# A change to a kernel

A Trainium2 kernel in Tile. Each change is traced through the code before it is run; then its result is given, and at the end why.

## The inputs

From the reference program:

~~~python
D_MODEL = 1024
BATCH = 1
SEQ = 512
DEPTH = 1
GRID_W = 64
CTX_LEN = 256
MIX_W = D_MODEL
GDN_W = MIX_W // 2
GDN_DK = 128
GDN_DV = 128
GDN_HEADS = GDN_W // GDN_DV
SSM_W = MIX_W - GDN_W
SSM_HEADDIM = 64
SSM_HEADS = SSM_W // SSM_HEADDIM
SSM_GROUPS = 2
SSM_STATE = 128
SHORT_CONV = 3
CHUNK = 64
D_FF = ((8 * D_MODEL // 3 + 127) // 128) * 128
FFN_CONV = 3
EPS = 1e-6
GDN_SPLITS = (GDN_HEADS * GDN_DK, GDN_HEADS * GDN_DK, GDN_HEADS * GDN_DV, GDN_W, 2 * GDN_HEADS, 2 * GDN_HEADS)
SSM_SPLITS = (SSM_W, SSM_W, SSM_GROUPS * SSM_STATE, SSM_GROUPS * SSM_STATE, 2 * SSM_HEADS)
IN_DIM = sum(GDN_SPLITS) + sum(SSM_SPLITS)
GDN_CONV_CH = 2 * GDN_HEADS * GDN_DK + GDN_HEADS * GDN_DV
SSM_CONV_CH = SSM_W + 2 * SSM_GROUPS * SSM_STATE
DEPTH_2 = 2
Q_BLOCK = 128
N_A = DEPTH_2 // 2
N_B = DEPTH_2 - N_A
ALPHA = (2.0 * DEPTH_2) ** 0.25
BETA = (8.0 * DEPTH_2) ** -0.25
A_HEAD_DIM = 64
A_HEADS = D_MODEL // A_HEAD_DIM
LORA_W = 64
LORA_A = 64
LORA_G = 128
def setup_inputs(seed=0):
    out = dict(first_inputs(seed))
    for name, value in second_inputs(seed + 1).items():
        if name != "x":
            out[name + "_2"] = value
    return out
def setup_inputs(seed=0):
    import zlib
    import numpy as np
    out = dict(_drawn_inputs(seed))
    spreads = {}
    factors = {'ctx': 3.745,
     'c_ctx': 5.155,
     'b_ada': 3.844,
     'norm1_g': 2.746,
     'gdn_norm_g': 6.624,
     'ssm_conv_b': 7.277,
     'ssm_D': 35.432,
     'ssm_norm_g': 4.793,
     'norm2_g': 3.63,
     'ffn_conv_b': 8.0,
     'a_w1_2': 8.0,
     'a_w2_2': 8.0,
     'a_a0_2': 7.003,
     'a_k_k_2': 19.452,
     'a_k_a_2': 5.488,
     'a_lnx_g_2': 5.904,
     'a_lnx_b_2': 8.0,
     'b_subln_g_2': 5.179}
    for name, (base, spread) in spreads.items():
        noise = np.random.default_rng([zlib.crc32(name.encode()), seed]).standard_normal(out[name].shape)
        drawn = base * np.exp(spread * noise) if base else spread * noise
        out[name] = jnp.asarray(drawn.astype(out[name].dtype))
    for name, factor in factors.items():
        out[name] = (out[name] * factor).astype(out[name].dtype)
    return out
~~~

## The kernel

This version passes the check below. Parts that the changes do not touch are left out, as marked.

~~~python
import math
from contextlib import contextmanager
import numpy as np
import concourse.bass as bass
from concourse import mybir
F32 = mybir.dt.float32
F32R = mybir.dt.float32r
AF = mybir.ActivationFunctionType
ALU = mybir.AluOpType
AX = mybir.AxisListType
PSUM = bass.MemoryType.PSUM
DRAM = bass.MemoryType.DRAM
L = 512
LC = 256
# ... lines 15 to 18 left out
EXP_M05 = math.exp(-0.5)
HALF = (slice(0, 64), slice(64, 128))
# ... lines 21 to 74 left out
def _pack(i):
# ... lines 76 to 116 left out
    vec = {
# ... lines 118 to 125 left out
        "mu": _cm(i["a_mu_2"][0]), "w0": _cm(i["a_w0_2"][0]), "a0": _cm(i["a_a0_2"][0]),
        "k_k": _cm(i["a_k_k_2"][0]), "k_a": _cm(i["a_k_a_2"][0]), "r_k": _cm(i["a_r_k_2"][0].reshape(-1)),
        "lxg": _cm(i["a_lnx_g_2"][0]), "lxb": _cm(i["a_lnx_b_2"][0]),
# ... lines 129 to 133 left out
def weave(*streams):
    done, parked = {}, []
    heap = [(0.0, i, g) for i, g in enumerate(streams)]
    while heap:
        heap.sort(key=lambda e: e[:2])
        t, i, g = heap.pop(0)
        try:
            y = next(g)
        except StopIteration:
            continue
        if isinstance(y, str):
            done[y] = t
            heap.append((t, i, g))
            back = [e for e in parked if all(n in done for n in e[3])]
            parked = [e for e in parked if e not in back]
            heap += [(max([e[0]] + [done[n] for n in e[3]]), e[1], e[2]) for e in back]
        elif isinstance(y, tuple):
            if all(n in done for n in y):
                heap.append((max([t] + [done[n] for n in y]), i, g))
            else:
                parked.append((t, i, g, y))
# ... lines 155 to 166 stand in the diff
        self.n += 1
        kw = {"bufs": 1, "reuse_waits": "tile"}
        with self.tc.tile_pool(name=f"phase{self.n}", **kw) as p:
            self.pools.append((p, bufs))
            if banks:
                assert sum(banks.values()) <= 8
                with self.tc.tile_pool(name=f"banks{self.n}", space=PSUM, **kw) as self.ps:
                    self.banks = banks
                    yield
            else:
                yield
            self.pools.pop()
    def tile(self, tag, shape=(128, L), dt=F32):
        self.n += 1
        pool, bufs = next((p, b[tag]) for p, b in reversed(self.pools) if tag in b)
        return pool.tile(list(shape), dt, tag=tag, name=f"{tag}_{self.n}", bufs=bufs)
    def keep(self, name, shape, dt=F32):
        self.n += 1
        return self.pk.tile(list(shape), dt, tag=name, name=f"{name}_{self.n}", bufs=1)
    def scratch(self, name, shape, bufs=1):
        self.n += 1
        return self.pd.tile(list(shape), F32, tag=name, name=f"{name}_{self.n}", bufs=bufs)
    def bank(self, tag="mm"):
        self.n += 1
        return self.ps.tile([128, 512], F32, tag=tag, name=f"{tag}_{self.n}", bufs=self.banks[tag])
    def C(self, k, lo=0, hi=None):
        o, w = self.coff[k]
        return self.cst[:, o + lo:o + (w if hi is None else hi)]
    def V(self, k, lo=0, n=None):
        o, w = self.voff[k]
        return self.vec[:, o + lo:o + (w if n is None else lo + n)]
# ... lines 198 to 200 left out
    def spend(self, engine, out, least, rate):
        n = 1
        for k in out.shape[1:]:
            n *= k
        self.cost[engine] += least + n / rate
    def mm(self, out, l, r, **kw):
        full = l.dtype == F32R and r.shape[-1] >= 256
        self.spend("pe", out, 0.0, 2400.0 if full else 600.0 if l.shape[-1] > 64 else 790.0)
        self.nc.tensor.matmul(out, l, r, **kw)
# ... lines 210 to 212 left out
    def act(self, out, in_, f=AF.Identity, **kw):
        self.spend("act", out, 0.2, 1400.0)
        self.nc.scalar.activation(out, in_, f, **kw)
    def round(self, out, in_):
        self.spend("act", out, 0.2, 1400.0)
        self.nc.scalar.copy(out, in_)
    def copy(self, out, in_):
        self.spend("dve", out, 0.06, 960.0)
        self.nc.vector.tensor_copy(out, in_)
    def tt(self, out, a, b, op):
        self.spend("dve", out, 0.06, 960.0)
        self.nc.vector.tensor_tensor(out, a, b, op=op)
    def stt(self, out, a, s, b, op0, op1):
        self.spend("dve", out, 0.06, 960.0)
        self.nc.vector.scalar_tensor_tensor(out, a, s, b, op0, op1)
    def ts(self, out, a, s1, op0, s2=None, op1=None):
        self.spend("dve", out, 0.06, 960.0)
        if op1 is None:
            self.nc.vector.tensor_scalar(out, a, s1, None, op0)
        else:
            self.nc.vector.tensor_scalar(out, a, s1, s2, op0, op1)
    def recip(self, out, in_):
        self.nc.vector.reciprocal(out, in_)
    def unit(self, src, kt=8, view=None):
        nc = self.nc
        raw = self.tile("wr", (128, 1024))
        hi, lo = self.tile("wh", (128, 1024), F32R), self.tile("wl", (128, 1024), F32R)
        n = kt * 128
        nc.sync.dma_start(raw[:, :n], src.rearrange("p k m -> p (k m)"))
        self.round(hi[:, :n], raw[:, :n])
        self.tt(lo[:, :n], raw[:, :n], hi[:, :n].bitcast(F32), ALU.subtract)
        m = view or 128
        return hi.rearrange("p (k m) -> p k m", m=m), lo.rearrange("p (k m) -> p k m", m=m)
    def split(self, src, tag, n=L):
        hi, lo = self.tile(tag, (128, n), F32R), self.tile(tag, (128, n), F32R)
        self.round(hi, src)
        self.tt(lo, src, hi.bitcast(F32), ALU.subtract)
        return hi, lo
    def mm3(self, ps, wh, wl, ah, al, first, last):
        mm = self.mm
        mm(ps, wh, ah, start=first, stop=False)
        mm(ps, wh, al, start=False, stop=False)
        mm(ps, wl, ah, start=False, stop=last)
    def gemm(self, ps, w, acts, kt=8):
        hi, lo = w
        for k in range(kt):
            self.mm3(ps, hi[:, k, :], lo[:, k, :], acts[k][0], acts[k][1], k == 0, k == kt - 1)
    def add_square(self, acc, x, first, n=L):
# ... lines 261 to 263 left out
            s = self.tile("se", (128, n))
# ... lines 265 to 267 left out
        ps = self.bank("l2")
# ... lines 269 to 271 left out
        self.act(r, r, AF.Exp, scale=-0.5)
        return r
    def modulated(self, x, rstd, gs, sh, hi, lo, n=L):
        t = self.tile("ct", (128, n))
        self.stt(t, x, gs, rstd, ALU.mult, ALU.mult)
        self.act(hi, t, bias=sh)
# ... lines 278 to 280 left out
        e = self.tile("se", (128, n))
        self.act(e, x, AF.Exp, scale=-1.0)
        self.sigmoid_tail(e)
        self.tt(out, x, e, ALU.mult)
    def sigmoid_tail(self, e):
        self.ts(e, e, 1.0, ALU.add, 1e19, ALU.min)
        self.act(e, e, AF.Ln)
        self.act(e, e, AF.Exp, scale=-1.0)
# ... lines 289 to 361 left out
        rc = self.rstd_of(sc, LC)
# ... lines 363 to 377 left out
                w = self.tile("wl", (128, 1024))
# ... lines 379 to 417 left out
        self.S, self.mix = {}, []
# ... lines 419 to 424 left out
        order = [("small", 0)]
# ... lines 426 to 429 left out
        for nm, i in order:
# ... lines 431 to 440 left out
        tag, bk = (("sA", "pA"), ("hx", "mm"))[h0]
# ... lines 442 to 453 left out
    def project(self, nm, i):
        w = self.unit(self.a["w_in"][self.COLS[nm] + i])
        for which, acts, n in (("c", self.hc, LC), ("x", self.hx, L)):
# ... lines 457 to 464 left out
                o = self.tile("ct")
# ... lines 466 to 469 left out
            else:
                if which == "c":
                    if i % 2 == 0:
                        self.pair[nm, i // 2] = self.tile("x", (128, 2, LC))
# ... lines 474 to 476 left out
                t = self.tile("ct", (128, n))
# ... lines 478 to 498 left out
        ps = self.bank("l2")[:, :n]
        self.mm(ps, self.C("ones"), t, start=True, stop=True)
        self.act(t, ps, AF.Ln, bias=self.C("val", 0, 1))
        self.act(t, t, AF.Exp, scale=-0.5)
        self.stt(o, o, scale, t, ALU.mult, ALU.mult)
    def row_scalars(self, which, n):
# ... lines 505 to 507 left out
        t, sp, val, gcum = (self.tile("sA", (64, n)) for _ in range(4))
# ... lines 509 to 513 left out
        self.act(t, t, AF.Ln, bias=1.0)
# ... lines 515 to 529 left out
        for off, cs in ((0, 64), (64, 128)):
            for d in range(2):
                g = gcum[32 * d:32 * d + 32].rearrange("p (c i) -> p c i", i=cs)
                last = g[:, :, cs - 1:cs] if d == 0 else g[:, :, 0:1]
# ... lines 534 to 537 left out
        tk = self.tile("AB", (128, nb, 2, 128))
# ... lines 539 to 549 left out
        gb, ke, kd, sb, xd = (self.keep(nm + which, (128, 2, h, nb)) for nm, h in
                              (("gbias", 4), ("kesc", 4), ("kdsc", 4), ("sbias", 8), ("xsc", 8)))
        for d in range(2):
            self.tt(gb[:, d], v[:, 0, 1, d, 4:8], v[:, 0, 0, d, 0:4], ALU.subtract)
            self.tt(kd[:, d], v[:, 0, 1, d, 4:8], v[:, 1, 0, d, 0:4], ALU.add)
            self.tt(sb[:, d], v[:, 0, 1, d, 8:16], v[:, 0, 0, d, 8:16], ALU.subtract)
            self.tt(xd[:, d], v[:, 0, 1, d, 8:16], v[:, 1, 1, d, 8:16], ALU.add)
            self.act(ke[:, d], v[:, 0, 0, d, 0:4], AF.Exp)
        self.act(kd, kd, AF.Exp)
        self.act(xd, xd, AF.Exp)
        self.rows[which] = {"rh": rh, "gb": gb, "ke": ke, "kd": kd, "sb": sb, "xd": xd}
# ... lines 561 to 565 left out
    def inverse(self, src, masks, dirs, tag, bk, out=None):
        nc = self.nc
        nb = 8
        flat = lambda a: a.rearrange("p b i -> p (b i)")
        def mask(k):
            return self.C(k).unsqueeze(1).to_broadcast([128, nb, 64])
        D, off = (self.tile(tag, (128, nb, 64)) for _ in range(2))
        self.tt(D, src, mask(masks[0]), ALU.mult)
        comp, U16, pr = (self.tile("small", (128, nb, 16)) for _ in range(3))
        nc.vector.tensor_reduce(comp, D.rearrange("p b (r i) -> p b i r", r=4), AX.X, ALU.add)
        AB = self.broadcast_rows(flat(comp))
        self.copy(U16, self.C("d16").unsqueeze(1).to_broadcast([128, nb, 16]))
        self.tt(off, src, mask(masks[1]), ALU.mult)
        yield 5.0
        for j in range(15):
            yield 0.4
            for lo, hi, d in dirs:
                jj = j if d == 0 else 15 - j
                a, z = (jj + 1, 16) if d == 0 else (0, jj)
# ... lines 585 to 590 stand in the diff
        nc.vector.transpose(flat(T), flat(D))
        yield 1.5
        def prod(l, r):
            ps = self.bank(bk)
            for b in range(nb):
                for s in HALF:
                    w = l(b, s)
                    k = s if w.shape[0] == 64 else slice(0, 128)
                    self.mm(ps[s, b * 64:(b + 1) * 64], w, r[k, b, :], start=True, stop=True)
            return ps.rearrange("p (b i) -> p b i", i=64)
        ps = prod(lambda b, s: off[s, b], T)
        FT = [self.tile(tag, (128, 4, 2, 64)) for _ in range(2)]
        for i, f in enumerate(FT):
            for h, s in enumerate(HALF):
                nc.gpsimd.memset(f[HALF[1 - h], :, h], 0.0)
                self.act(f[s, :, h], ps[s, 4 * i:4 * i + 4], AF.Copy)
        yield 2.0
        W = D
        for step in range(3):
            ps = prod(lambda b, s: FT[b // 4][:, b % 4, HALF.index(s)], W)
            if step == 2 and out:
                for i, o in enumerate(out):
                    bs = slice(4 * i, 4 * i + 4)
                    for s in HALF:
                        self.tt(o[s, :, s], D[s, bs], ps[s, bs], ALU.add)
            else:
                W = (off, T, off)[step]
                self.tt(W, D, ps, ALU.add)
            yield 2.0
        return W
    def broadcast_rows(self, comp):
        nc = self.nc
        sd = self.scratch("invs", (128, 128), bufs=6)
        nc.sync.dma_start(sd, comp)
        AB = [self.tile("AB", (128, 8, 128)) for _ in range(2)]
# ... lines 626 to 629 left out
    def gdn_prep(self, which, heads, tag, bk):
# ... lines 631 to 637 left out
        R = self.rows[which]
        mm, ident = self.mm, self.C("ident")
# ... lines 640 to 668 left out
            g1 = self.tile("st", (128, 8))
# ... lines 670 to 695 left out
        def scaled(nm, d):
# ... lines 697 to 701 left out
        for d in range(2):
            pw, pu = self.bank(bk), self.bank(bk)
# ... lines 704 to 717 left out
    def gdn_chain(self, which, heads, tag, bk):
        nc, S = self.nc, self.S
        x, h0 = which == "x", heads[0]
        nbh = 4 // len(heads)
        mm = self.mm
# ... lines 723 to 725 left out
        for step in range(nch):
            for i, h in enumerate(heads):
                for d in range(2):
# ... lines 729 to 731 left out
                    W, Q = HALF[c], HALF[1 - c]
# ... lines 733 to 741 left out
                        vn = self.tile("vn", (128, 128))
# ... lines 743 to 748 left out
                        s1 = self.tile("S", (128, 128))
# ... lines 750 to 767 left out
        ms = self.tile("st", (128, 4))
        for b in range(4):
            sq = self.tile("vn", (128, 128))
            self.act(sq, o[:, b], AF.Square, accum_out=ms[:, b:b + 1])
        self.act(ms, ms, AF.Ln, scale=1.0 / 128, bias=self.C("val", 0, 1))
        self.act(ms, ms, AF.Exp, scale=-0.5)
        for b in range(4):
            self.act(o[:, b], o[:, b], AF.Copy, scale=ms[:, b:b + 1])
        ps = self.bank("l2")
        for b in range(4):
            self.tr(ps[:, b * 128:(b + 1) * 128], o[:, b, :], self.C("ident"))
        z = self.tile("ct")
# ... lines 780 to 786 left out
        R = self.rows[which]
        mm, ident = self.mm, self.C("ident")
        if x:
            xtok = [t[:, i] for t in (self.tile("wr", (128, 2, 512)) for _ in range(2)) for i in range(2)]
            bt = self.tile("wl", (128, 2, 2, 2, 128))
            btok = [bt[:, 0], bt[:, 1]]
            hs = [t[:, i] for t in (self.tile(w, (128, 2, 512)) for w in ("wh", "wh", "wl")) for i in range(2)]
# ... lines 794 to 847 left out
    def ssd_out(self, H):
        nc = self.nc
        R = self.rows["x"]
        mm = self.mm
# ... lines 852 to 861 left out
        acc, self.Y = self.tile("acc"), []
        for t in range(4):
# ... lines 864 to 872 left out
                    e = self.tile("se", (128, 4, 128))
# ... lines 874 to 885 left out
            for d in range(2):
                pe = self.bank("l2")
                r = 32 * d + 8 + 2 * t
                sp = self.tile("vn", (128, 2, 64), F32R)
# ... lines 890 to 893 left out
                po = self.bank("l2")
# ... lines 895 to 899 left out
            z = self.tile("ct")
# ... lines 901 to 907 left out
        ps = self.bank("l2")
        self.mm(ps, self.C("ones"), self.yacc, start=True, stop=True)
        r = self.tile("lt")
        self.act(r, ps, AF.Ln, scale=1.0 / 512, bias=self.C("val", 0, 1))
        self.act(r, r, AF.Exp, scale=-0.5)
# ... lines 913 to 935 left out
    def conv_glu(self):
# ... lines 937 to 942 left out
        for f0, nf in ((0, 8), (8, 8), (16, 6)):
            hid = []
            for f in range(f0, f0 + nf):
# ... lines 946 to 948 left out
                t = self.tile("ct")
# ... lines 950 to 952 left out
                pu = self.bank()
# ... lines 954 to 969 left out
    def conv2d(self, t, ps, f):
        tv = t.rearrange("p (y x) -> p y x", x=64)
        pv = ps.rearrange("p (y x) -> p y x", x=64)
        w = lambda dy, dx: self.V("fcw", 22 * (3 * (dy + 1) + dx + 1) + f, 1)
        self.act(t, ps, AF.Identity, scale=w(0, 0), bias=self.V("fcb", f, 1))
        for dy in (-1, 0, 1):
            for dx in (-1, 0, 1):
                if dy or dx:
                    y0, y1, x0, x1 = max(0, -dy), 8 - max(0, dy), max(0, -dx), 64 - max(0, dx)
                    o = tv[:, y0:y1, x0:x1]
                    self.stt(o, pv[:, y0 + dy:y1 + dy, x0 + dx:x1 + dx], w(dy, dx), o, ALU.mult, ALU.add)
    def add_stats(self, m, x):
        if m == 0:
            self.s1, self.acc = self.tile("s1"), self.tile("acc")
            self.copy(self.s1, x)
# ... lines 985 to 987 left out
    def layer_norm(self, l):
        mm, ones = self.mm, self.C("ones")
        p1, p2 = self.bank("l2"), self.bank("l2")
        mm(p1, ones, self.s1, start=True, stop=True)
        mm(p2, ones, self.acc, start=True, stop=True)
        mean, r, sq = (self.tile("lt") for _ in range(3))
        self.act(mean, p1, AF.Copy, scale=1.0 / 1024)
        self.act(sq, p1, AF.Square, scale=1.0 / 1024)
        self.stt(r, p2, 1.0 / 1024, sq, ALU.mult, ALU.subtract)
        self.ts(r, r, 0.0, ALU.max)
        self.act(r, r, AF.Ln, bias=self.C("val", 1, 2))
        self.act(r, r, AF.Exp, scale=-0.5)
        self.tt(mean, mean, r, ALU.mult)
        for k in range(8):
            x = self.x[k]
            self.tt(x, x, r, ALU.mult)
            self.tt(x, x, mean, ALU.subtract)
            self.act(x, x, AF.Identity, scale=self.V("lng", 8 * l + k, 1), bias=self.V("lnb", 8 * l + k, 1))
    def rwkv(self):
        self.rc = self.keep("rc", (128, 24))
# ... lines 1008 to 1150 stand in the diff
            ps = self.bank()
            self.gemm(ps, u, acts)
            x = self.x[m]
            if xd is not None:
                x = self.tile("ct")
                self.nc.scalar.dma_start(x, xd[m])
# ... lines 1157 to 1288 stand in the diff
    def mlp_body(self, l):
        acts = [self.split(self.x[k], "a") for k in range(8)]
        for g in range(4):
            hid = []
            for f in range(8 * g, 8 * g + 8):
                w = self.unit(self.a["w_m1"][l, f])
                ps = self.bank()
                self.gemm(ps, w, acts)
                t = self.tile("ct")
                self.act(t, ps, AF.Relu)
                hi, lo = self.tile("h", dt=F32R), self.tile("h", dt=F32R)
                self.act(hi, t, AF.Square)
                self.tt(t, t, t, ALU.mult)
                self.tt(lo, t, hi.bitcast(F32), ALU.subtract)
                hid.append((hi, lo))
            for m in range(8):
                w = self.unit(self.a["w_m2"][l, m, :, 8 * g:8 * g + 8, :])
                ps = self.bank()
                self.gemm(ps, w, hid)
                self.stt(self.x[m], self.x[m], ALPHA if g == 0 else 1.0, ps, ALU.mult, ALU.add)
# ... lines 1309 to 1319 left out
    def attention(self):
        with self.phase({"mm": 2, "pv": 2, "l2": 2, "at": 2}, a=16, vt=8, kq=6, e=6, aT=3, AB=1, w2=2, ct=3, se=3, lt=3):
            self.attention_body()
    def attention_body(self):
        nc = self.nc
        mm, ident = self.mm, self.C("ident")
        bt = self.tile("AB", (32, 2, 640))
# ... lines 1327 to 1341 left out
        spill = self.scratch("spx2", (8, 128, 512))
# ... lines 1343 to 1349 left out
            tmp = self.tile("ct")
# ... lines 1351 to 1357 left out
        outs = []
        for t in range(8):
            if t % 4 == 0:
                bias = self.tile("AB", (128, 4, 512))
# ... lines 1362 to 1372 left out
        outs = [self.split(o, "a") for o in outs]
# ... lines 1374 to 1379 left out
        l = self.tile("w2", (128, 256))
        d = self.a["lam"]
        nc.scalar.dma_start(l, bass.AP(tensor=d.tensor, offset=d.offset, ap=[[0, 128], [1, 256]]))
        p = self.tile("w2", (128, 2, 64))
        lv = l.rearrange("p (a b i) -> p a b i", a=2, b=2)
        self.tt(p, lv[:, :, 0, :], lv[:, :, 1, :], ALU.mult)
        s = self.tile("st", (128, 2))
# ... lines 1387 to 1391 left out
    def attend(self, t, k, q, bias, vt, nlam, g1):
        nc = self.nc
        mm, ident = self.mm, self.C("ident")
        po = self.bank("pv")
        for b in range(4):
            n = 128 * (b + 1)
            p, w = [], []
            for s in HALF:
# ... lines 1400 to 1402 left out
                st = self.tile("st", (128, 4))
# ... lines 1404 to 1420 left out
        ms = self.tile("st", (128, 4))
        for b in range(4):
            sq = self.tile("vn", (128, 128))
            self.act(sq, pv[:, b], AF.Square, accum_out=ms[:, b:b + 1])
        self.act(ms, ms, AF.Ln, scale=1.0 / 128, bias=self.C("val", 1, 2))
        self.act(ms, ms, AF.Exp, scale=-0.5)
        y = self.tile("ct", (128, 4, 128))
        self.tt(y, pv, ms.unsqueeze(2).to_broadcast([128, 4, 128]), ALU.mult)
        ps = self.bank("at")
# ... lines 1430 to 1432 left out
        self.act(o, ps, AF.Copy, scale=g1)
# ... lines 1434 to 1446 left out
~~~

## The check

Each version is built for the chip and then run in the instruction-level simulator with its race detector on. The run must end, and the outputs must be finite and agree with the reference within bounds. A version can fail by a data race, a semaphore race, a deadlock, NaN or inf, wrong values, a read of memory that it has not written, or a refusal by the build. The simulator fills memory that was never written with NaN and refuses most reads of bytes that still belong to an earlier tile. Tile gives a tile its slot at its first write; tiles of one tag take their slots in the order in which the code first writes them, while other ready work may be reordered; a deadlock over slots is found when the kernel is built.

## Change 1, to the kernel above

~~~diff
--- before.py
+++ after.py
@@ -155,12 +155,45 @@
         else:
             heap.append((t + y, i, g))
     assert not parked, [e[3] for e in parked]
+def schedule(cost, *streams):
+    done, parked = set(), []
+    clock = dict.fromkeys(cost, 0.0)
+    live = [(0.0, i, g) for i, g in enumerate(streams)]
+    end = 0.0
+    while live or parked:
+        back = [e for e in parked if e[3]()]
+        parked = [e for e in parked if e not in back]
+        live += [(max(e[0], end), e[1], e[2]) for e in back]
+        now = clock["pe"]
+        late = [e for e in live if e[0] <= now]
+        e = min(late, key=lambda e: (e[1] == 0, e[0], e[1])) if late else min(live, key=lambda e: e[:2])
+        live.remove(e)
+        t, i, g = e
+        start = end = max(now, t)
+        before = dict(cost)
+        try:
+            y = next(g)
+        except StopIteration:
+            y = None
+        for k in cost:
+            if cost[k] > before[k]:
+                clock[k] = max(clock[k], start) + cost[k] - before[k]
+                end = max(end, clock[k])
+        if isinstance(y, str):
+            done.add(y)
+            live.append((end, i, g))
+        elif isinstance(y, tuple):
+            parked.append((end, i, g, lambda y=y: all(n in done for n in y)))
+        elif callable(y):
+            parked.append((end, i, g, y))
+        elif y is not None:
+            live.append((end + y, i, g))
 class Net:
     PERM = {"x": 8, "acc": 1, "s1": 1, "wr": 2, "wl": 2, "wh": 2, "small": 6, "vn": 4, "st": 10}
     def __init__(self, tc, a, out, coff, voff, dbg=None, stop=None):
         self.tc, self.nc, self.a, self.out = tc, tc.nc, a, out
         self.coff, self.voff, self.dbg, self.stop = coff, voff, dbg or {}, stop
-        self.n = 0
+        self.n = self.rows_free = 0
         self.cost = dict.fromkeys(("pe", "dve", "act"), 0.0)
     @contextmanager
     def phase(self, banks=None, **bufs):
@@ -585,6 +618,7 @@
                 u, o = U16[:, lo:hi, a:z], pr[:, lo:hi, a:z]
                 self.tt(o, AB(jj)[:, lo:hi, a:z], U16[:, lo:hi, jj:jj + 1].to_broadcast([128, hi - lo, z - a]), ALU.mult)
                 self.tt(u, u, o, ALU.subtract)
+        self.rows_free += 1
         T = self.tile(tag, (128, nb, 64))
         self.tt(D.rearrange("p b (r i) -> p b r i", r=4), U16.unsqueeze(2).to_broadcast([128, nb, 4, 16]),
                 self.C("m16").rearrange("p (r i) -> p r i", r=4).unsqueeze(1).to_broadcast([128, nb, 4, 16]), ALU.mult)
@@ -1008,143 +1042,246 @@
         self.ts(self.rc[:, 0:8], self.V("w0"), -1.0, ALU.mult)
         self.ts(self.rc[:, 8:16], self.V("a0"), -1.0, ALU.mult)
         self.ts(self.rc[:, 16:24], self.V("k_a"), -1.0, ALU.mult, 1.0, ALU.add)
-        self.spill = {nm: self.scratch("sp" + nm, (8, 128, 512)) for nm in ("x", "k", "v", "kk", "kp", "pc", "rate")}
-        with self.phase(xr=8, gh=2):
-            with self.phase({"mm": 3, "l2": 1, "lo": 3, "la": 1}, xx=8, b=32, l=6, lh=2, w2=6, cm=1, ct=3, se=2, sp=6):
-                self.time_projections()
-            with self.phase({"mm": 2, "r0": 2, "r1": 2, "r2": 2}, r0=9, r1=9, r2=9, R0=4, R1=4, R2=4, AB=2, w2=6, rr=4):
+        self.xd = self.scratch("spx", (8, 128, 512))
+        with self.phase(xk=8, xs=16, gh=2, lh=2):
+            with self.phase({"mm": 2}, lw=8, ls=2, xx=3, l=8, ct=1, se=2):
+                self.token_shifts()
+            with self.phase({"mm": 2, "r0": 2, "r1": 2, "r2": 2}, r0=7, r1=7, R0=4, R1=4, AB=4, w2=6, rr=4, cm=1):
                 self.time_mix()
         with self.phase({"mm": 6, "l2": 2}, a=16, ct=2, se=3, lt=3):
             outs = [self.split(o, "a") for o in self.outs]
-            self.residual(outs, self.a["w_o1"], self.spill["x"])
+            self.residual(outs, self.a["w_o1"], self.xd)
             self.layer_norm(0)
             for k in range(8):
                 self.show(f"x3_{k}", self.x[k])
-    def time_projections(self):
+    def token_shifts(self):
         nc = self.nc
         for k in range(8):
-            nc.sync.dma_start(self.spill["x"][k], self.x[k])
-        self.cmask = self.tile("cm")
-        nc.vector.memset(self.cmask, 1.0)
-        nc.vector.memset(self.cmask.rearrange("p (c i) -> p c i", i=64)[:, :, 0:1], 0.0)
-        self.shift = {"k": [], "v": [], "r": []}
-        self.xx = []
+            nc.sync.dma_start(self.xd[k], self.x[k])
+        def halves(w):
+            hi, lo = self.tile("lw", (128, 8, 128), F32R), self.tile("lw", (128, 8, 128), F32R)
+            self.round(hi, w)
+            self.tt(lo, w, hi.bitcast(F32), ALU.subtract)
+            return hi, lo
+        maps = []
+        for nm, parts in (("w_l1", ((1, HALF[0]), (4, HALF[1]))), ("w_g1", ((5, slice(0, 128)),))):
+            raw, scaled = self.tile("wr", (128, 8, 128)), self.tile("ls", (128, 8, 128))
+            nc.sync.dma_start(raw, self.a[nm][0])
+            for m, c in parts:
+                mu = self.V("mu", 8 * m, 8).unsqueeze(2).to_broadcast([128, 8, c.stop - c.start])
+                self.tt(scaled[:, :, c], raw[:, :, c], mu, ALU.mult)
+            maps.append((self.bank(), halves(raw), halves(scaled)))
+        self.shift = {"k": [], "r": [], "v": []}
         for k in range(8):
-            t = self.tile("xx")
-            self.tt(t[:, 1:], self.x[k][:, :511], self.x[k][:, 1:], ALU.subtract)
-            self.ts(t[:, 0:1], self.x[k][:, 0:1], -1.0, ALU.mult)
-            self.xx.append(t)
-        weave(self.shifts(), self.time_gemms(), self.loras(), self.decays_and_rates())
-    def shifted(self, m, k, tag):
-        t = self.tile("ct" if m else tag)
-        self.stt(t, self.xx[k], self.V("mu", 8 * m + k, 1), self.x[k], ALU.mult, ALU.add)
-        return self.split(t, tag) if m else t
-    def shifts(self):
-        for nm, m, tag, after in (("k", 2, "b", ()), ("v", 3, "b", ("hid",)), ("r", 0, "xr", ("gh",))):
-            yield after
-            for k in range(8):
-                self.shift[nm].append(self.shifted(m, k, tag))
-                yield 1.3
-            yield "x" + nm
-    def time_gemms(self):
-        for nm in "kv":
-            yield ("x" + nm,)
-            for t in range(8):
-                ps = self.bank()
-                self.gemm(ps, self.unit(self.a["w_" + nm][t]), self.shift[nm])
-                o = self.tile("sp")
-                self.act(o, ps, AF.Copy)
-                self.nc.sync.dma_start(self.spill[nm][t], o)
-                yield 5.2
-            yield nm
-    def loras(self):
-        def first(m, w):
-            hi, lo = self.unit(self.a[w][0])
-            ps = self.bank("la")
-            for k in range(8):
-                ah, al = self.shifted(m, k, "l")
-                self.mm3(ps, hi[:, k], lo[:, k], ah, al, k == 0, k == 7)
-                yield 1.8
-            return ps
-        yield ("xk",)
-        hid = self.tile("ct")
-        ps = yield from first(1, "w_l1")
-        t = self.tile("se", (64, 512))
-        self.act(t, ps[0:64], AF.Exp, scale=2.0)
-        self.sigmoid_tail(t)
-        self.ts(hid[0:64], t, -2.0, ALU.mult, 1.0, ALU.add)
-        ps = yield from first(4, "w_l1")
+            x, d = self.x[k], self.tile("xx")
+            self.tt(d[:, 1:], x[:, :511], x[:, 1:], ALU.subtract)
+            self.ts(d[:, 0:1], x[:, 0:1], -1.0, ALU.mult)
+            xs, ds = self.split(x, "l"), self.split(d, "l")
+            for ps, w, wm in maps:
+                self.mm3(ps, w[0][:, k], w[1][:, k], *xs, k == 0, False)
+                self.mm3(ps, wm[0][:, k], wm[1][:, k], *ds, False, k == 7)
+            for nm, m in (("k", 2), ("v", 3), ("r", 0)):
+                t = self.tile("xk" if nm == "k" else "xs")
+                self.stt(t, d, self.V("mu", 8 * m + k, 1), x, ALU.mult, ALU.add)
+                self.shift[nm].append(t)
+        hid, t = self.tile("ct"), self.tile("se")
+        ps = maps[0][0]
+        self.act(t[0:64], ps[0:64], AF.Exp, scale=2.0)
+        self.sigmoid_tail(t[0:64])
+        self.ts(hid[0:64], t[0:64], -2.0, ALU.mult, 1.0, ALU.add)
         self.act(hid[64:128], ps[64:128], AF.Copy)
         self.hid = self.split(hid, "lh")
-        yield "hid"
-        yield ("xv",)
-        ps = yield from first(5, "w_g1")
         t = self.tile("se")
-        self.act(t, ps, AF.Exp, scale=-1.0)
+        self.act(t, maps[1][0], AF.Exp, scale=-1.0)
         self.sigmoid_tail(t)
         self.gh = self.split(t, "gh")
-        yield "gh"
     def second(self, t, i):
-        nc = self.nc
         w = self.tile("w2", (128, 128))
         hi, lo = self.tile("w2", (128, 128), F32R), self.tile("w2", (128, 128), F32R)
-        nc.sync.dma_start(w, self.a["w_l2"][t, :, i])
+        self.nc.sync.dma_start(w, self.a["w_l2"][t, :, i])
         self.round(hi, w)
         self.tt(lo, w, hi.bitcast(F32), ALU.subtract)
         return hi, lo
-    def decays_and_rates(self):
-        nc = self.nc
-        yield ("hid", "k")
-        for t in range(8):
-            hi, lo = self.second(t, 0)
-            pd, pr = self.bank("lo"), self.bank("lo")
-            for s, p in zip(HALF, (pd, pr)):
-                self.mm3(p, hi[s], lo[s], self.hid[0][s], self.hid[1][s], True, True)
-            k = self.tile("sp")
-            nc.sync.dma_start(k, self.spill["k"][t])
-            sg, pc = self.tile("se"), self.tile("sp")
-            self.act(sg, pd, AF.Exp, scale=-1.0, bias=self.rc[:, t:t + 1])
-            self.sigmoid_tail(sg)
-            nc.vector.tensor_tensor_scan(pc, self.cmask, sg, 0.0, ALU.mult, ALU.add)
-            nc.sync.dma_start(self.spill["pc"][t], pc)
-            yield 2.0
-            rate = self.tile("sp")
-            self.act(rate, pr, AF.Exp, scale=-1.0, bias=self.rc[:, 8 + t:9 + t])
-            self.sigmoid_tail(rate)
-            nc.sync.dma_start(self.spill["rate"][t], rate)
-            yield 1.5
-            kk, sq = self.tile("sp"), self.tile("se")
-            self.act(sq, k, AF.Square, scale=self.V("k_k", t, 1))
-            ps = self.bank("l2")
-            self.mm(ps, self.C("blk64"), sq, start=True, stop=True)
-            self.ts(sq, ps, 1e-24, ALU.max)
-            self.act(sq, sq, AF.Ln, scale=2.0 ** 24)
-            self.act(sq, sq, AF.Exp, scale=-0.5, bias=self.C("val", 3, 4))
-            self.stt(kk, k, self.V("k_k", t, 1), sq, ALU.mult, ALU.mult)
-            nc.sync.dma_start(self.spill["kk"][t], kk)
-            self.act(rate, rate, AF.Identity, scale=self.V("k_a", t, 1), bias=self.rc[:, 16 + t:17 + t])
-            self.tt(k, k, rate, ALU.mult)
-            nc.sync.dma_start(self.spill["kp"][t], k)
-            yield 2.5
     def time_mix(self):
-        self.outs, self.rr, self.last = [None] * 8, [None] * 8, None
-        def pairs(i):
-            yield 15.0 * i
-            for t in range(i, 8, 3):
-                yield from self.wkv_pair(t, i)
+        self.outs, self.kvr = [None] * 8, {}
+        self.cmask = self.tile("cm")
+        self.nc.vector.memset(self.cmask, 1.0)
+        self.nc.vector.memset(self.cmask.rearrange("p (c i) -> p c i", i=64)[:, :, 0:1], 0.0)
+        todo = list(range(8))
+        self.rows_free = 2
+        tags = (("r0", ["R0"] * 4, "r0"), ("r1", ["R1"] * 4, "r1"), ("xk", ["wh", "wl"] * 2, "r2"))
+        def pairs(tag):
+            if tag[0] == "xk":
+                yield ("k7",)
+            while todo:
+                t = todo.pop(0)
+                yield from self.wkv_pair(t, *tag)
                 self.show(f"yo_{t}", self.outs[t])
-        weave(self.receptances(), *(pairs(i) for i in range(3)))
-    def receptances(self):
-        for t in range(8):
+        schedule(self.cost, self.heads_projections(), *(pairs(g) for g in tags))
+    def heads_projections(self):
+        order = [("k", t) for t in range(8)] + [(nm, t) for t in range(8) for nm in "vr"]
+        for nm, t in order:
             w = self.tile("wr", (128, 8, 128))
-            self.nc.sync.dma_start(w, self.a["w_r"][t])
+            self.nc.sync.dma_start(w, self.a["w_" + nm][t])
             ps = self.bank()
             for k in range(8):
-                self.mm(ps, w[:, k], self.shift["r"][k], start=k == 0, stop=k == 7)
-                yield 0.9 if t < 3 else 4.0
-            self.rr[t] = o = self.tile("rr")
+                self.mm(ps, w[:, k], self.shift[nm][k], start=k == 0, stop=k == 7)
+                yield 0.0
+            self.kvr[nm, t] = o = self.tile("x" if nm == "k" else "rr")
             self.act(o, ps, AF.Copy)
-            yield f"r{t}"
+            yield f"{nm}{t}"
+    def wkv_pair(self, t, tag, tags2, bk):
+        nc, mm = self.nc, self.mm
+        tags2 = list(tags2)
+        ch = lambda a: a.rearrange("p (c i) -> p c i", i=64)
+        own, far = HALF, HALF[::-1]
+        eye = [self.C("ident", 64 * h, 64 * h + 64) for h in range(2)]
+        def double(zero=False):
+            o = self.tile(tags2.pop(0), (128, 8, 2, 64))
+            for h in range(2 if zero else 0):
+                nc.gpsimd.memset(o[far[h], :, h], 0.0)
+            return o
+        def prod(to, l, r, ps=None):
+            ps = ps or [self.bank(bk)] * 2
+            for c in range(8):
+                for h in range(2):
+                    mm(ps[h][to[h], 64 * c:64 * c + 64], l[:, 64 * c:64 * c + 64], r(c, h), start=True, stop=True)
+            return [ch(p) for p in ps]
+        def mask(k, s=slice(0, 128)):
+            return self.C(k)[s].unsqueeze(1).to_broadcast([s.stop - s.start, 8, 64])
+        w2 = self.second(t, 0)
+        yield (f"k{t}",)
+        k = self.kvr.pop(("k", t))
+        pd, pr = self.bank(bk), self.bank(bk)
+        for s, p in zip(HALF, (pd, pr)):
+            self.mm3(p, w2[0][s], w2[1][s], self.hid[0][s], self.hid[1][s], True, True)
+        sg, pc, rate, sq, kk = (self.tile(tag) for _ in range(5))
+        self.act(sg, pd, AF.Exp, scale=-1.0, bias=self.rc[:, t:t + 1])
+        self.act(sq, k, AF.Square, scale=self.V("k_k", t, 1))
+        self.act(rate, pr, AF.Exp, scale=-1.0, bias=self.rc[:, 8 + t:9 + t])
+        self.sigmoid_tail(sg)
+        self.spend("dve", sg, 0.06, 960.0)
+        nc.vector.tensor_tensor_scan(pc, self.cmask, sg, 0.0, ALU.mult, ALU.add)
+        self.sigmoid_tail(rate)
+        yield 1.0
+        ps = self.bank(bk)
+        mm(ps, self.C("blk64"), sq, start=True, stop=True)
+        EP = sg
+        self.act(EP, pc, AF.Exp, scale=-EXP_M05)
+        EN = pc
+        self.act(EN, pc, AF.Exp, scale=EXP_M05)
+        self.ts(sq, ps, 1e-24, ALU.max)
+        self.act(sq, sq, AF.Ln, scale=2.0 ** 24)
+        self.act(sq, sq, AF.Exp, scale=-0.5, bias=self.C("val", 3, 4))
+        self.stt(kk, k, self.V("k_k", t, 1), sq, ALU.mult, ALU.mult)
+        self.act(sq, rate, AF.Identity, scale=self.V("k_a", t, 1), bias=self.rc[:, 16 + t:17 + t])
+        kp = k
+        self.tt(kp, k, sq, ALU.mult)
+        EL = self.tile("st", (128, 8))
+        self.copy(EL, ch(EP)[:, :, 63])
+        A = double(True)
+        for h, s in enumerate(own):
+            self.copy(A[s, :, h, 0:1], ch(kk)[s, :, 0:1])
+            self.tt(A[s, :, h, 1:64], ch(kk)[s, :, 1:64], ch(EP)[s, :, 0:63], ALU.mult)
+        self.tt(rate, EN, rate, ALU.mult)
+        B = kk
+        self.stt(B, kk, -1.0, rate, ALU.mult, ALU.mult)
+        yield 0.5
+        yield lambda: self.rows_free > 0
+        self.rows_free -= 1
+        inv = self.inverse(prod(own, B, lambda c, h: A[:, c, h])[0], ("n16", "po"), ((0, 8, 0),), tag, bk)
+        yield next(inv) - 3.0
+        yield (f"r{t}", f"v{t}")
+        r, v = self.kvr.pop(("r", t)), self.kvr.pop(("v", t))
+        W = double()
+        ps = prod(far, v, lambda c, h: eye[h])
+        for h, s in enumerate(far):
+            self.act(W[s, :, h], ps[h][s], AF.Copy)
+        sq = self.tile(tag)
+        self.stt(sq, r, self.V("r_k", t, 1), kp, ALU.mult, ALU.mult)
+        ps = self.bank(bk)
+        mm(ps, self.C("blk64"), sq, start=True, stop=True)
+        vb = v
+        self.tt(vb, v, ps, ALU.mult)
+        K = kp
+        self.tt(K, kp, EN, ALU.mult)
+        R = double(True)
+        for h, s in enumerate(own):
+            self.tt(R[s, :, h], ch(r)[s], ch(EP)[s], ALU.mult)
+        yield 0.3
+        ps = prod(far, K, lambda c, h: A[:, c, h])
+        for h, s in enumerate(far):
+            self.tt(A[s, :, h], ps[h][s], mask("strict", s), ALU.mult)
+        yield 0.0
+        QB = self.tile(tag, (128, 8, 64))
+        self.tt(QB, prod(own, B, lambda c, h: R[:, c, h])[0], mask("incl"), ALU.mult)
+        ps = prod(far, K, lambda c, h: R[:, c, h])
+        for h, s in enumerate(far):
+            self.tt(R[s, :, h], ps[h][s], mask("incl", s), ALU.mult)
+        yield 0.0
+        T = double()
+        ps = [self.bank(bk) for _ in range(2)]
+        prod(own, B, lambda c, h: eye[h], ps=ps)
+        for h, p in enumerate(prod(far, K, lambda c, h: eye[h], ps=ps)):
+            self.act(T[:, :, h], p, AF.Copy)
+        yield 0.0
+        out = self.tile("x")
+        self.copy(out, vb)
+        vb = out
+        U = yield from inv
+        Y = self.tile(tag, (128, 8, 64))
+        sums = self.tile("st", (128, 16))
+        for c in range(8):
+            ps = self.bank(bk)
+            px, pu, pS, py = (ps[:, 64 * i:64 * i + 64] for i in range(4))
+            def add(p, l, r, first=False):
+                for h in range(2):
+                    mm(p[own[h]], l(h), r(h), start=first, stop=True, skip_group_check=not first)
+            w = lambda h: W[:, c, h]
+            X = self.tile("vn", (128, 64))
+            if c:
+                add(px, lambda h: A[:, c, h], w, True)
+                self.copy(X, px)
+                add(py, lambda h: R[:, c, h], w)
+                if c < 7:
+                    add(pS, lambda h: eye[h], w)
+            else:
+                add(px, lambda h: A[far[h], c, h], lambda h: W[far[h], c, h], True)
+                add(py, lambda h: R[far[h], c, h], lambda h: W[far[h], c, h])
+                self.copy(X, px)
+            yield 0.3
+            add(pu, lambda h: U[own[h], c], lambda h: X[own[h]])
+            self.copy(W[own[0], c, 0], pu[own[0]])
+            self.act(W[own[1], c, 1], pu[own[1]], AF.Copy)
+            yield 0.3
+            if c < 7:
+                add(pS, lambda h: T[:, c, h], w)
+                self.ts(W[own[0], c + 1, 0], pS[own[0]], EL[own[0], c:c + 1], ALU.mult)
+                self.act(W[own[1], c + 1, 1], pS[own[1]], AF.Copy, scale=EL[own[1], c:c + 1])
+            add(py, lambda h: QB[own[h], c], lambda h: W[own[h], c, h])
+            self.act(Y[:, c], py, AF.Identity, accum_out=sums[:, c:c + 1])
+            yield 0.1
+        w2 = self.second(t, 1)
+        mu, var = sums[:, 0:8], sums[:, 8:16]
+        self.ts(mu, mu, -1.0 / 64, ALU.mult)
+        for c in range(8):
+            d = self.tile("vn", (128, 64))
+            self.act(d, Y[:, c], AF.Square, bias=mu[:, c:c + 1], accum_out=var[:, c:c + 1])
+        self.act(var, var, AF.Ln, scale=1.0 / 64, bias=self.C("val", 2, 3))
+        self.act(var, var, AF.Exp, scale=-0.5)
+        self.tt(mu, mu, var, ALU.mult)
+        for c in range(8):
+            self.act(Y[:, c], Y[:, c], AF.Identity, scale=var[:, c:c + 1], bias=mu[:, c:c + 1])
+        yield 1.0
+        ps = prod(own, Y.rearrange("p c i -> p (c i)"), lambda c, h: eye[h])[0]
+        yo = self.tile(tag)
+        self.act(yo, ps.rearrange("p c i -> p (c i)"), AF.Identity, scale=self.V("lxg", t, 1), bias=self.V("lxb", t, 1))
+        self.tt(vb, vb, yo, ALU.add)
+        ps = self.bank(bk)
+        self.mm3(ps, *w2, *self.gh, True, True)
+        self.tt(vb, vb, ps, ALU.mult)
+        self.outs[t] = vb
+        yield 0.0
     def residual(self, acts, w, xd=None):
         for m in range(8):
             u = self.unit(w[m])
@@ -1157,132 +1294,6 @@
                 self.x[m] = self.tile("x")
             self.stt(self.x[m], x, ALPHA, ps, ALU.mult, ALU.add)
             self.add_stats(m, self.x[m])
-    def wkv_pair(self, t, i):
-        nc, mm, sp = self.nc, self.mm, self.spill
-        tag, tag2 = f"r{i}", f"R{i}"
-        ch = lambda a: a.rearrange("p (c i) -> p c i", i=64)
-        own, far = HALF, HALF[::-1]
-        eye = [self.C("ident", 64 * h, 64 * h + 64) for h in range(2)]
-        def load(nm):
-            o = self.tile(tag)
-            nc.sync.dma_start(o, sp[nm][t])
-            return o
-        def double(zero=False):
-            o = self.tile(tag2, (128, 8, 2, 64))
-            for h in range(2 if zero else 0):
-                nc.gpsimd.memset(o[far[h], :, h], 0.0)
-            return o
-        def prod(to, l, r, ps=None):
-            ps = ps or [self.bank(tag)] * 2
-            for c in range(8):
-                for h in range(2):
-                    mm(ps[h][to[h], 64 * c:64 * c + 64], l[:, 64 * c:64 * c + 64], r(c, h), start=True, stop=True)
-            return [ch(p) for p in ps]
-        def mask(k, s=slice(0, 128)):
-            return self.C(k)[s].unsqueeze(1).to_broadcast([s.stop - s.start, 8, 64])
-        pc, kk, rate, kp, v = (load(nm) for nm in ("pc", "kk", "rate", "kp", "v"))
-        EP = self.tile(tag)
-        self.act(EP, pc, AF.Exp, scale=-EXP_M05)
-        EN = pc
-        self.act(EN, pc, AF.Exp, scale=EXP_M05)
-        EL = self.tile("st", (128, 8))
-        self.copy(EL, ch(EP)[:, :, 63])
-        A = double(True)
-        for h, s in enumerate(own):
-            self.copy(A[s, :, h, 0:1], ch(kk)[s, :, 0:1])
-            self.tt(A[s, :, h, 1:64], ch(kk)[s, :, 1:64], ch(EP)[s, :, 0:63], ALU.mult)
-        self.tt(rate, EN, rate, ALU.mult)
-        B = kk
-        self.stt(B, kk, -1.0, rate, ALU.mult, ALU.mult)
-        yield 4.0
-        inv = self.inverse(prod(own, B, lambda c, h: A[:, c, h])[0], ("n16", "po"), ((0, 8, 0),), tag, tag)
-        yield next(inv)
-        yield (f"r{t}",)
-        r, sq = self.rr[t], rate
-        self.stt(sq, r, self.V("r_k", t, 1), kp, ALU.mult, ALU.mult)
-        ps = self.bank(tag)
-        mm(ps, self.C("blk64"), sq, start=True, stop=True)
-        vb = self.tile("x")
-        self.tt(vb, v, ps, ALU.mult)
-        K = kp
-        self.tt(K, kp, EN, ALU.mult)
-        R = double(True)
-        for h, s in enumerate(own):
-            self.tt(R[s, :, h], ch(r)[s], ch(EP)[s], ALU.mult)
-        yield 2.0
-        ps = prod(far, K, lambda c, h: A[:, c, h])
-        for h, s in enumerate(far):
-            self.tt(A[s, :, h], ps[h][s], mask("strict", s), ALU.mult)
-        yield 1.5
-        W = double()
-        ps = prod(far, v, lambda c, h: eye[h])
-        for h, s in enumerate(far):
-            self.act(W[s, :, h], ps[h][s], AF.Copy)
-        yield 1.0
-        QB = self.tile(tag, (128, 8, 64))
-        self.tt(QB, prod(own, B, lambda c, h: R[:, c, h])[0], mask("incl"), ALU.mult)
-        ps = prod(far, K, lambda c, h: R[:, c, h])
-        for h, s in enumerate(far):
-            self.tt(R[s, :, h], ps[h][s], mask("incl", s), ALU.mult)
-        yield 2.0
-        T = double()
-        ps = [self.bank(tag) for _ in range(2)]
-        prod(own, B, lambda c, h: eye[h], ps=ps)
-        for h, p in enumerate(prod(far, K, lambda c, h: eye[h], ps=ps)):
-            self.act(T[:, :, h], p, AF.Copy)
-        yield 1.5
-        U = yield from inv
-        Y = self.tile(tag, (128, 8, 64))
-        sums = self.tile("st", (128, 16))
-        for c in range(8):
-            ps = self.bank(tag)
-            px, pu, pS, py = (ps[:, 64 * i:64 * i + 64] for i in range(4))
-            def add(p, l, r, first=False):
-                for h in range(2):
-                    mm(p[own[h]], l(h), r(h), start=first, stop=True, skip_group_check=not first)
-            w = lambda h: W[:, c, h]
-            if c:
-                add(px, lambda h: A[:, c, h], w, True)
-                add(py, lambda h: R[:, c, h], w)
-                if c < 7:
-                    add(pS, lambda h: eye[h], w)
-            else:
-                add(px, lambda h: A[far[h], c, h], lambda h: W[far[h], c, h], True)
-                add(py, lambda h: R[far[h], c, h], lambda h: W[far[h], c, h])
-            X = self.tile("vn", (128, 64))
-            self.copy(X, px)
-            add(pu, lambda h: U[own[h], c], lambda h: X[own[h]])
-            self.copy(W[own[0], c, 0], pu[own[0]])
-            self.act(W[own[1], c, 1], pu[own[1]], AF.Copy)
-            if c < 7:
-                add(pS, lambda h: T[:, c, h], w)
-                self.ts(W[own[0], c + 1, 0], pS[own[0]], EL[own[0], c:c + 1], ALU.mult)
-                self.act(W[own[1], c + 1, 1], pS[own[1]], AF.Copy, scale=EL[own[1], c:c + 1])
-            add(py, lambda h: QB[own[h], c], lambda h: W[own[h], c, h])
-            self.act(Y[:, c], py, AF.Identity, accum_out=sums[:, c:c + 1])
-            yield 1.6
-        w2 = self.second(t, 1)
-        mu, var = sums[:, 0:8], sums[:, 8:16]
-        self.ts(mu, mu, -1.0 / 64, ALU.mult)
-        for c in range(8):
-            d = self.tile("vn", (128, 64))
-            self.act(d, Y[:, c], AF.Square, bias=mu[:, c:c + 1], accum_out=var[:, c:c + 1])
-        yield 2.0
-        self.act(var, var, AF.Ln, scale=1.0 / 64, bias=self.C("val", 2, 3))
-        self.act(var, var, AF.Exp, scale=-0.5)
-        self.tt(mu, mu, var, ALU.mult)
-        for c in range(8):
-            self.act(Y[:, c], Y[:, c], AF.Identity, scale=var[:, c:c + 1], bias=mu[:, c:c + 1])
-        ps = prod(own, Y.rearrange("p c i -> p (c i)"), lambda c, h: eye[h])[0]
-        yield 3.0
-        yo = self.tile(tag)
-        self.act(yo, ps.rearrange("p c i -> p (c i)"), AF.Identity, scale=self.V("lxg", t, 1), bias=self.V("lxb", t, 1))
-        self.tt(vb, vb, yo, ALU.add)
-        ps = self.bank(tag)
-        self.mm3(ps, *w2, *self.gh, True, True)
-        self.tt(vb, vb, ps, ALU.mult)
-        self.outs[t] = vb
-        yield 1.5
     def mlp(self, l):
         with self.phase({"mm": 6, "l2": 2}, a=16, h=32, ct=4, se=3, lt=3):
             self.mlp_body(l)
~~~

### Trace

1. Hunks in order.
- `schedule`: a new build-time interleaver driven by `self.cost`; it emits no instruction.
- `__init__` and `inverse`: counter `rows_free`, raised after the 15-step loop.
- `rwkv`: DRAM spill reduced to `xd`. Outer tags xk=8, xs=16, gh=2, lh=2. First phase lw=8, ls=2, xx=3, l=8, ct=1, se=2, banks mm=2. Second phase r0=7, r1=7, R0=4, R1=4, AB=4, w2=6, rr=4, cm=1.
- `token_shifts`: LoRA maps accumulate in two banks; k, v, r shifts are kept in float32.
- `time_mix`, `heads_projections`: k outputs in tag "x"; the third stream uses "xk", "wh", "wl".
- `wkv_pair`: absorbs decays and rates, adds `out = self.tile("x")`, moves `copy(X, px)`.

2. SBUF per partition. PERM: x 16, acc 2, s1 2, wr/wl/wh 8 each, small 3, vn 2, st under 1, about 50 KiB. Outer: 16+32+4+4 = 56. First phase: 32+8+6+16+2+4 = 68, total 174. Second phase: 14+14+16+16+16+3+8+2 = 89, total 195. The passing version had outer 20 and first phase 16+64+12+4+3+2+6+4+12 = 123, total 193; its second phase 54+48+8+3+8 = 121, total 191. Growth is 2 KiB over the passing version's peak in `rwkv`. The kept tiles are left out, so no exact total can be formed. PSUM stays at 8 banks.

3. `token_shifts` arithmetic. W·(x + mu·d) = W·x + (mu·W)·d, with mu per partition and k, broadcast over columns. Parts (1, columns 0:64) and (4, 64:128) match the old `ps[0:64]` and `ps[64:128]`. `start` is set only at k = 0 in the first `mm3`, one bank per map. Slots: lw 8 of 8, ls 2 of 2, wr 2 of 2, l 4 per trip. The shifts read x[k] before "x" is reallocated. Nothing is short here.

4. Does the build-time loop end? Stream 0 never parks: it yields 0.0 or a string. Its order is k0..k7, v0, r0, v1 and so on. A pair takes a `rows_free` token and returns it inside `yield from inv`, after waiting only on r and v names that stream 0 will emit. With AB=4 and two tiles per inverse, two tokens fit. `next(inv) - 3.0` gives 2.0, a number. One gap: two parked streams can both see `rows_free > 0` at value 1 and both resume, since the test and the decrement are separate. A third pair of AB tiles would then be needed while four are live. That is possible, not shown.

5. Tag r0, 7 slots, one pair. Five tiles first: sg (EP), pc (EN), rate, sq, kk (B). `rate` and the first `sq` die at `stt(B, ...)`. Live 3, plus D, off = 5, second sq = 6, QB = 7 at most. After the T products EP, EN, B are dead. The inverse then holds D, off, T, two FT, plus QB = 6, then Y. It fits. For "xk", the 8 shift tiles are last read by the k7 matmuls, and that stream starts after `("k7",)`.

6. Third stream doubles: `["wh","wl"]*2` popped as A wh, W wl, R wh, T wl, two per tag, 4 KiB each. No `unit` call runs in this phase. The next pair of the stream starts after the earlier one ends. Closed by the counts.

7. Tag "x", 8 slots, is the tight one. The old x tiles die after `token_shifts` and the `xd` DMA. k0..k7 take all 8. Pair t frees k_t after the last `prod(far, K, eye)`, and `out = self.tile("x")` follows it. The count stays at 8 or less: each out replaces its k. Order question: "x" tiles are first written in code order, so out_0 must follow k7 or fit beside. Pair 0 needs r0 and v0, emitted after k7. So all k tiles precede any out, and out_t follows the last read of k_t in code. No cycle. `residual` behaves as before with outs in "x".

8. Tag "rr", 4 slots. v_t is kept as vb until `self.copy(out, vb)`; r_t until R is formed. Stream 0 is not throttled by any wait on consumers. How far ahead does it run in emission order? `key=(e[1] == 0, ...)` gives it lowest priority among late streams, but it runs whenever the others have time beyond `clock["pe"]`. Each projection costs 8 × 512/600 = 6.8 on the PE clock, 24 of them 164 in all. After a trip its time is `end`, equal to the PE clock, so it is always late, except after an ACT copy. So it fills every gap in which the pair streams are ahead of the PE clock.

9. Running this by hand. k0..k7 end near 55, v0 and r0 near 68, v1, r1 near 82, v2, r2 near 96. Pair 0 frees v0, r0 shortly after 68, pair 1 after 82. Pair 2 starts after k7 but needs a `rows_free` token. Both tokens were taken by pairs 0 and 1 early, and pair 0 returns its token only after its 15-step loop. Each trip there has 2 DVE ops of about 0.13 plus 0.4, so about 10 in all, after about 12 of preparation: token near 90. Pair 2 proceeds and consumes v2, r2 near 100. Pair 3 can start only when pair 0 ends.

10. Length of pair 0 after the loop: the products about 4 × 1.3 + 8, the chunk loop 8 × about 3, the tail about 8, with each step rounded up by a stream 0 matmul of 0.85 and contention with other streams. It ends near 145 or later. Pair 3 then needs about 20 more before its reads of v3 and r3. Meanwhile stream 0 has perhaps 60 % of PE time: from 96 it emits v3, r3, v4, r4 in 27 of its own cost, by about 140, and v5 by about 150. Four slots hold v3, r3, v4, r4; v5 is the fifth.

11. Does a fifth tile deadlock? The write of v5 is an ACT copy that needs a free slot, released by pair 3 code emitted later. Tile gives the slot at first write and may reorder other ready work, so the copy can stall while pair 3 proceeds. It holds an "mm" bank, which pairs do not use: they use `bk`. Tags shared between stream 0 and pairs: "x" only, settled in step 7; "wr" is private. Pair 3 needs v3, r3, already written. Pair 5 needs v5, r5, which need pair 3 to free two slots. Cross-stream order on shared tags st, vn, small, w2, AB follows emission, where pair 5's reads come after pair 3's start. Pair 5 takes its AB and small tiles before awaiting v5, and pair 3 precedes it in `todo`. No cycle is found.

12. Tag "w2", 6 slots, 3 per `second`. Three streams can hold hi and lo, 2 each, with the raw tile short-lived. First uses need only `hid` and banks; pairs 0 and 1 hold 4 plus one raw, and their mm3 sit after `k{t}`. The third stream starts after k7. Later `second(t,1)` holds across one yield; a stalled allocation depends on another stream's later matmuls, which need none of this stream's tiles except by shared-tag order. Tight, not cyclic on the printed lines.

13. Values. EP overwrites sg after the scan; EP is written before EN overwrites pc. `kk` reads k before `kp` overwrites it. `rate` stays unmodified, the k_a factor going to sq. W reads v before `vb` overwrites it. `copy(X, px)` between matmuls of one bank is serialized by Tile's bank tracking; the first add into each of pu, pS and py finds cleared bits, `start` being set only on px.

14. Weighing. No certain fault was found. The possible ones are a slot deadlock on AB, w2 or rr, then space. The riskiest new access is `out = self.tile("x")`, closed by its place after the last read of K. The forecast is a pass.

Verdict before the run: it passes the check (chance of passing: 62 in 100).

### Result

The version passed the check.

## Why change 1 passed

A near version failed with a data race:

~~~text
PsumBankConflict: PSUM bank conflict (core 0): PE WRITE(r0_1969_9838) and the earlier PE WRITE(r0_1969_9838) both use PSUM bank 3, partitions 0-31, and nothing orders them: the earlier instruction is PE instruction #4574 and engine PE is only synchronized with PE instructions through #4572. PSUM collision: two Tensor Engine matmuls from different row tiles (stationary operands at SBUF partitions 64 and 0, tiling mode 64x64) write the same PSUM bank quadrant (partitions 0-63 and 0-63) without ordering. The PE array runs different row tiles of one tiling mode concurrently; on trn2 this is NRT error 1004 (PSUM_COLLISION) at 4 or more fp32 columns per matmul and silently wrong sums at 1-2 column [cut]
~~~

From that version to this one (the hunks that bear on the fault; 9 others are left out):

~~~diff
--- before.py
+++ after.py
@@ -1246,6 +1248,6 @@
             else:
                 add(px, lambda h: A[far[h], c, h], lambda h: W[far[h], c, h], True)
+                add(py, lambda h: R[far[h], c, h], lambda h: W[far[h], c, h])
                 self.copy(X, px)
-                add(py, lambda h: R[far[h], c, h], lambda h: W[far[h], c, h])
             yield 0.3
             add(pu, lambda h: U[own[h], c], lambda h: X[own[h]])
~~~

The weak place is chunk `c = 0` of `wkv_pair`, where px, pu, pS and py share one bank. For h = 0, `add(py, lambda h: R[far[h], c, h], ...)` has its stationary operand at partition 64 and writes PSUM partitions 0-63. `add(pu, lambda h: U[own[h], c], ...)` writes the same partitions from partition 0. The message and the Trainium skill, "PSUM — Partial Sum Buffer", agree on the rule: different row tiles of one tiling mode must not write one bank quadrant unordered, and queue order does not separate them.

The near version emitted `self.copy(X, px)` before the py adds. The copy then followed only the px matmuls. pu, which reads X, was ordered after px but not after py. The message names operands at 64 and 0 on tile `r0_1969_9838`, in tiling mode 64x64. In the printed code only px and py of `c = 0` at h = 0 write partitions 0-63 from partition 64 in that mode, and the early copy covers px, so the unordered write is py at h = 0. The message gives no source lines for #4574 and #4572.

Here the copy stands after both adds, as in the original kernel. Tile serializes a VectorE read against earlier PE writes of its bank, so the copy waits for py and pu waits for the copy. For `c > 0` the early copy is harmless: px and py use `A[:, c, h]` and `R[:, c, h]`, spanning 128 rows. The chip is not run.

The trace in hindsight. The pass was forecast without testing the deciding risk. Step 13 came closest, with the copy "serialized by Tile's bank tracking", but never compared the row tiles of py and pu; step 14 named `out = self.tile("x")` instead.

Step 5, "first `sq` die at `stt(B, ...)`": its last read is earlier, `self.tt(kp, k, sq, ALU.mult)`. Step 13, "`rate` stays unmodified": true of the k_a factor, which goes to `sq`, but `self.tt(rate, EN, rate, ALU.mult)` then overwrites `rate`. The sums 174, 195, 193 and 191 recount correctly.

Steps 9 and 10 rested on guessed timings, step 2 on left-out kept tiles. The build settles the doubts on space and on AB, w2 and rr slots.

To carry over. When a PSUM read is moved among 64-row matmuls that share a bank, list each matmul's stationary start partition and output partitions. Any two of one tiling mode from different row tiles onto one quadrant need a wait chain or an explicit drain between them, and the moved read may have been that chain.
